# A change to a kernel

A Trainium2 kernel in Tile. Each change is traced through the code before it is run; then its result is given, and at the end why.

## The inputs

From the reference program:

~~~python
D_MODEL = 1024
BATCH = 1
SEQ = 512
DEPTH = 1
CONF_DIM = D_MODEL
CONF_KERNEL = 31
SSM_EXPAND = 2
SSM_INNER = SSM_EXPAND * D_MODEL
SSM_HEAD_DIM = 64
SSM_HEADS = SSM_INNER // SSM_HEAD_DIM
SSM_GROUPS = 4
SSM_STATE = 128
SSM_CONV = 5
SSM_CHUNK = 128
SSM_CONV_CH = SSM_INNER + 2 * SSM_GROUPS * SSM_STATE
IN_SPLITS = (2 * CONF_DIM, SSM_INNER, SSM_INNER, SSM_GROUPS * SSM_STATE,
             SSM_GROUPS * SSM_STATE, SSM_HEADS, SSM_HEADS, D_MODEL, D_MODEL)
IN_COLS = sum(IN_SPLITS)
N_EXPERTS = 32
TOP_K = 4
D_FF = D_MODEL
SWIGLU_ALPHA = 1.702
SWIGLU_LIMIT = 7.0
MOE_BLOCK = 128
EPS = 1e-6
kernel_name = "hybrid_conformer_ssd_moe_encoder"
~~~

The reference program's inputs, by name, type and shape:

~~~text
x: float32 [1, 512, 1024]
c: float32 [1, 1024]
ada_w: float32 [1, 1024, 6144]
ada_b: float32 [1, 6144]
norm_mix_g: float32 [1, 1024]
w_in: float32 [1, 1024, 9280]
conf_dw_w: float32 [1, 31, 1024]
conf_dw_b: float32 [1, 1024]
conf_ln_g: float32 [1, 1024]
conf_ln_b: float32 [1, 1024]
conf_out_w: float32 [1, 1024, 1024]
conf_out_b: float32 [1, 1024]
ssm_conv_w: float32 [1, 5, 3072]
ssm_conv_b: float32 [1, 3072]
dt_bias_f: float32 [1, 32]
dt_bias_b: float32 [1, 32]
a_log_f: float32 [1, 32]
a_log_b: float32 [1, 32]
ssm_d: float32 [1, 32]
ssm_norm_g: float32 [1, 2048]
ssm_out_w: float32 [1, 2048, 1024]
w_o: float32 [1, 1024, 1024]
norm_ffn_g: float32 [1, 1024]
router_w: float32 [1, 1024, 32]
router_b: float32 [1, 32]
w_gu: float32 [1, 32, 1024, 2048]
b_gu: float32 [1, 32, 2048]
w_down: float32 [1, 32, 1024, 1024]
b_down: float32 [1, 32, 1024]
final_ada_w: float32 [1024, 2048]
final_ada_b: float32 [2048]
final_norm_g: float32 [1024]
~~~

## The kernel

This version passes the check below. Parts that the changes do not touch are left out, as marked.

~~~python
import math
from contextlib import ExitStack
import concourse.bass as bass
import concourse.tile as tile
from concourse import mybir
from concourse._compat import with_exitstack
F32 = mybir.dt.float32
F32R = mybir.dt.float32r
BF16 = mybir.dt.bfloat16
I32 = mybir.dt.int32
U32 = mybir.dt.uint32
AF = mybir.ActivationFunctionType
ALU = mybir.AluOpType
PSUM = bass.MemoryType.PSUM
DRAM = bass.MemoryType.DRAM
P = 128
T = 512
NT = T // P
D = 1024
KT = D // P
HEADS = 32
HD = 64
NG = 4
HG = HEADS // NG
CONF_K = 31
SSM_K = 5
NE = 32
TOPK = 4
DFF = 1024
EPS = 1e-6
ALPHA = 1.702
LIMIT = 7.0
C_CONF_A, C_CONF_G, C_Z, C_XS, C_B, C_C, C_DT, C_GC, C_GS = (
    0, 1024, 2048, 4096, 6144, 6656, 7168, 7232, 8256)
@with_exitstack
def encoder_layer_kernel(ctx: ExitStack, tc: tile.TileContext, a, out):
    nc = tc.nc
    V, S, G, PE = nc.vector, nc.scalar, nc.gpsimd, nc.tensor
    const = ctx.enter_context(tc.tile_pool(name="const", bufs=1))
    dram = ctx.enter_context(tc.tile_pool(name="dram", bufs=1, space=DRAM))
    def rows_to_all(ap):
        n = ap.shape[-1]
        return bass.AP(tensor=ap.tensor, offset=ap.offset, ap=[[0, P], [1, n]])
    ones = const.tile([P, P], F32, name="ones")
    V.memset(ones, 1.0)
    ident = const.tile([P, P], F32, name="ident")
    upper = const.tile([P, P], F32, name="upper")
    lower = const.tile([P, P], F32, name="lower")
    G.affine_select(out=upper, in_=ones, pattern=[[1, P]], base=0, channel_multiplier=-1,
                    compare_op=ALU.is_ge, fill=0.0)
    G.affine_select(out=lower, in_=ones, pattern=[[-1, P]], base=0, channel_multiplier=1,
                    compare_op=ALU.is_ge, fill=0.0)
    V.tensor_mul(ident, upper, lower)
    mhalf = const.tile([P, NT], F32, name="mhalf")
    V.memset(mhalf, -0.5)
    sel = const.tile([2 * HEADS, HEADS], F32R, name="sel")
    V.tensor_add(sel, ident[:2 * HEADS, :HEADS], ident[:2 * HEADS, HEADS:2 * HEADS])
    selw = const.tile([P, HEADS], F32, name="selw")
# ... lines 59 to 62 left out
    dconst = dense.enter_context(tc.tile_pool(name="dconst", bufs=1))
    onesd = dconst.tile([P, P], F32, name="onesd")
    V.memset(onesd, 1.0 / D)
    ps = dense.enter_context(tc.tile_pool(name="ps", bufs=1, space=PSUM, reuse_waits="tile"))
    wp = dense.enter_context(tc.tile_pool(name="wp", bufs=1, reuse_waits="tile"))
    sb = dense.enter_context(tc.tile_pool(name="sb", bufs=1, reuse_waits="tile"))
    sb1 = dense.enter_context(tc.tile_pool(name="sb1", bufs=1, reuse_waits="tile"))
    sb0 = start.enter_context(tc.tile_pool(name="sb0", bufs=1, reuse_waits="tile", side="right"))
    def bank(tag, name, shape=(P, T)):
        bufs = {"mm": 3, "arg": 1, "cv": 1, "ss": 3}[tag]
        return ps.tile(list(shape), F32, tag=tag, bufs=bufs, name=name)
    NWRAW, NWS = 2, 3
    nsplit = [0]
    def wload(src, dims, name):
        raw = wp.tile([P] + dims, F32, tag="raw", bufs=NWRAW, name=name + "_raw")
        nc.sync.dma_start(raw, src)
        return raw, dims, name
    def wsplit(loaded):
        raw, dims, name = loaded
        hi = wp.tile([P] + dims, F32R, tag="hi", bufs=NWS, name=name + "_hi")
        lo = wp.tile([P] + dims, F32R, tag="lo", bufs=NWS, name=name + "_lo")
        S.copy(hi, raw)
        nsplit[0] += 1
        (G if nsplit[0] % 2 == 0 else V).tensor_sub(lo, raw, hi.bitcast(F32))
        return hi, lo
# ... lines 88 to 90 left out
    def group_tiles(g):
        return ([("B", g), ("C", g)] + [("X", 4 * g + j) for j in range(4)] + [("Z", 4 * g + j) for j in range(4)])
# ... lines 93 to 95 left out
    def weave(x, y):
        out_, x, y = [], list(x), list(y)
        while x or y:
            if x:
                out_.append(x.pop(0))
            if y:
                out_.append(y.pop(0))
        return out_
# ... lines 104 to 107 left out
        tiles = group_tiles(g)
# ... lines 109 to 113 left out
    def src_of(t):
        kind, i = t
        if kind == "co":
            return w_co[:, :, i * P:(i + 1) * P], [KT, P]
        if kind in ("so", "sp"):
            return w_so[:, 0 if kind == "so" else 1, :, i * P:(i + 1) * P], [KT, P]
        if kind == "dt":
            return w_in[:, :, C_DT:C_DT + 2 * HEADS], [KT, 2 * HEADS]
        c0 = {"a": C_CONF_A, "g": C_CONF_G, "X": C_XS, "Z": C_Z, "B": C_B, "C": C_C, "gc": C_GC, "gs": C_GS}[kind]
        return w_in[:, :, c0 + i * P:c0 + (i + 1) * P], [KT, P]
    loaded, parts, halves, ypart, hpart = {}, {}, {}, {}, {}
    def do_load(n):
        if n < len(seq) and n not in loaded and n not in parts:
            src, dims = src_of(seq[n])
            loaded[n] = wload(src, dims, f"w{seq[n][0]}{seq[n][1]}")
    def do_split(n):
        if n < len(seq) and n not in parts:
            parts[n] = wsplit(loaded.pop(n))
    cin = sb0.tile([KT, P], F32, name="cin")
    nc.sync.dma_start(cin, a["c"][0].rearrange("(k p) -> k p", p=P))
    xt = sb0.tile([P, NT, D], F32, name="xt")
    ada_w, ada_b = a["ada_w"][0], a["ada_b"][0]
    prm0 = sb0.tile([3 * KT, P], F32, name="prm0")
# ... lines 137 to 141 left out
    for q in range(2):
        for h in range(2):
            for k in range(KT):
                raw = sb0.tile([P, T], F32, tag="araw", bufs=8, name=f"ada{q}{h}_{k}")
# ... lines 146 to 150 left out
    cact = sb0.tile([KT, P], F32, name="cact")
    S.activation(cact, cin, AF.Tanh, scale=0.5)
# ... lines 153 to 157 left out
    cT = const.tile([P, KT], F32, name="cT")
    V.tensor_copy(cT, pc[:, :KT])
    pm0 = dconst.tile([P, 3 * KT], F32, name="pm0")
    V.tensor_copy(pm0, pc[:, 32:56])
    V.tensor_scalar(pm0[:, 2 * KT:], pm0[:, 2 * KT:], 1.0, None, ALU.add)
    ssq = sb0.tile([P, NT], F32, name="ssq")
    rstd = sb0.tile([P, NT], F32, name="rstd")
    junk = sb0.tile([P, D], F32, name="junk")
    for tt in range(NT):
        S.activation(junk, xt[:, tt, :], AF.Square, accum_out=ssq[:, tt:tt + 1])
    S.activation(rstd, ssq, AF.Copy, bias=EPS, scale=1.0 / D)
# ... lines 169 to 172 left out
    for k in range(KT):
        pt = bank("mm", f"xT{k}")
        for tt in range(NT):
            PE.transpose(pt[:, tt * P:(tt + 1) * P], xt[:, tt, k * P:(k + 1) * P], ident)
        xT = sb0.tile([P, T], F32, name=f"xTs{k}")
# ... lines 178 to 181 left out
    uh = [sb.tile([P, T], F32R, tag="U", bufs=16, name=f"uh{k}") for k in range(KT)]
    ul = [sb.tile([P, T], F32R, tag="U", bufs=16, name=f"ul{k}") for k in range(KT)]
    KH = KT // 2
    def u_half(q):
        accs = [sb0.tile([P, T], F32, tag="acc", bufs=4, name=f"acc{q}{h}") for h in range(2)]
# ... lines 187 to 194 left out
        sh1 = const.tile([P, KH], F32, name=f"sh1{q}")
        sg1 = const.tile([P, KH], F32, name=f"sg1{q}")
# ... lines 197 to 206 left out
    def product_part(n, ks, pt):
        t = seq[n]
        hi, lo = parts[n]
        if t[0] == "dt":
            pt = pt[:2 * HEADS]
        for k in ks:
            rh, rl = (hpart[k] if t[0] == "co" else ypart[k] if t[0] == "so" else ypart[KT + k] if t[0] == "sp"
                      else (uh[k], ul[k]))
            PE.matmul(pt, hi[:, k, :], rh, start=(k == 0 and t[0] != "sp"), stop=False)
            PE.matmul(pt, hi[:, k, :], rl, start=False, stop=False)
            PE.matmul(pt, lo[:, k, :], rh, start=False, stop=(k == KT - 1 and t[0] != "so"))
        return pt
# ... lines 219 to 226 left out
    prm1 = sb0.tile([NP1, D], F32, name="prm1")
# ... lines 228 to 230 left out
    prm2 = sb0.tile([6, 3072], F32, name="prm2")
    nc.gpsimd.dma_start(prm2[0:5, :], a["ssm_conv_w"][0])
    nc.gpsimd.dma_start(prm2[5:6, :], a["ssm_conv_b"][0][None, :])
    prm3 = sb0.tile([16, P], F32, name="prm3")
    nc.gpsimd.dma_start(prm3, a["ssm_norm_g"][0].rearrange("(k p) -> k p", p=P))
    dtb = dconst.tile([P, 2, HEADS], F32, name="dtb")
    alog = dconst.tile([P, 2, HEADS], F32, name="alog")
    drow = dconst.tile([P, HEADS], F32, name="drow")
# ... lines 239 to 243 left out
    c2 = dconst.tile([P, 24, 6], F32, name="c2")
# ... lines 245 to 248 left out
    ssm_ng = dconst.tile([P, 16], F32, name="ssm_ng")
    S.copy(ssm_ng, pp[:, 160:176])
    pp = bank("ss", "pp1")
    c1 = dconst.tile([P, KT, NP1], F32, name="c1")
# ... lines 253 to 259 left out
    sbs = mixer.enter_context(tc.tile_pool(name="sbs", bufs=1, reuse_waits="tile", side="right"))
    shared = {"th", "HC", "m1", "lnsum", "lnmu", "araw", "adacc"}
    HCB, DMB = 8, 3
    def w512(tag, bufs, name, dt_=F32):
        return (sb1 if tag in shared else sbs).tile([P, T], dt_, tag=tag, bufs=bufs, name=name)
    def small(name, tag=None):
        return sbs.tile([P, NT, 2, HEADS], F32, tag=tag or name, bufs=2 if tag else 1, name=name)
    def bc4(t):
        return t[:, None].to_broadcast([P, NT, 2, HEADS])
    aneg = sbs.tile([P, 2, HEADS], F32, name="aneg")
    dt, dta, cdec, eA, wst, ddt = (small(n) for n in ("dt", "dta", "cdec", "eA", "wst", "ddt"))
    rsrc = [sbs.tile([64, T], F32, name=f"rsrc{d}") for d in range(2)]
    rcol = [sbs.tile([P, T], F32R, name=f"rcol{d}") for d in range(2)]
    rrow = [[sbs.tile([P, 4, P], F32R, name=f"rrow{j}{d}") for d in range(2)] for j in range(2)]
# ... lines 274 to 325 left out
    def conv5(ps_in, ct):
        acc = w512("cv5", 2, f"v{ct}")
        S.activation(acc, ps_in, AF.Identity, scale=c2[:, ct, 2:3], bias=c2[:, ct, 5:6])
        for k in (0, 1, 3, 4):
            s = k - SSM_K // 2
            lo_, hi_ = max(0, -s), T - max(0, s)
            V.scalar_tensor_tensor(acc[:, lo_:hi_], ps_in[:, lo_ + s:hi_ + s], c2[:, ct, k:k + 1],
                                   acc[:, lo_:hi_], ALU.mult, ALU.add)
        return acc
    def silu2(dst, half):
        t = w512("th", 2, "th")
        S.activation(t, half, AF.Tanh)
        V.scalar_tensor_tensor(dst, t, 1.0, half, ALU.add, ALU.mult)
    def transposes(src, name):
        pt = bank("mm", name)
        for c in range(NT):
            PE.transpose(pt[:, c * P:(c + 1) * P], src[:, c * P:(c + 1) * P], ident)
        return pt, pt.rearrange("p (c n) -> p c n", c=NT)
    grp, gates, merged, tl = {}, {}, [], {}
    hcs, m1s = {}, {}
    m1_d = dram.tile([KT, P, T], F32, name="m1_d")
    gs_d = dram.tile([KT, P, T], F32, name="gs_d")
    ysT_d = dram.tile([16, P, T], F32, name="ysT_d")
    def group(g):
        if g not in grp:
            grp[g] = dict(
                bT=w512("bT", 2, f"bT{g}"), cT=w512("cT", 2, f"cT{g}"),
                btm=sbs.tile([P, NT, P], F32, tag="btm", bufs=2, name=f"btm{g}"),
                x=sbs.tile([P, NT, T], F32, tag="XZ", bufs=3, name=f"xtm{g}"))
        return grp[g]
    def post(t, pt):
        kind, i = t
# ... lines 358 to 365 left out
        elif kind in ("B", "C"):
# ... lines 367 to 382 left out
        elif kind == "Z":
# ... lines 384 to 387 left out
            if j == 0:
                g["z"] = sbs.tile([P, NT, T], F32, tag="XZ", bufs=3, name=f"z{i // 4}")
# ... lines 390 to 415 left out
        elif kind == "co":
# ... lines 417 to 421 left out
            h_, l_ = (tl["mg"].tile([P, T], F32R, tag="Y", bufs=16, name=f"m{j}{i}") for j in "hl")
# ... lines 423 to 426 left out
    def head8(t, c, d, h0):
        return t[:, c, d, h0:h0 + HG, None].to_broadcast([P, HG, HD])
    def v8(t):
        return t.rearrange("p (h e) -> p h e", h=HG)
    def ssd(g):
# ... lines 432 to 434 left out
        H = {}
        todo = [(0, 0), (1, 3), (0, 1), (1, 2), (0, 2), (1, 1)]
        prev = {0: None, 1: None}
        def weighted(d, c):
            xw = w512("xw", 2, f"xw{g}{d}{c}")
            G.tensor_mul(v8(xw), v8(xtm[:, c, :]), head8(wst, c, d, h0))
            return xw
# ... lines 442 to 462 left out
        def args(c, half):
# ... lines 464 to 477 left out
            dm = sbs.tile([P, 4, P], F32, tag="dm", bufs=DMB, name=f"dm{g}{c}{half}")
# ... lines 479 to 485 left out
        def begin(c):
            cs = slice(c * P, (c + 1) * P)
            pcb = bank("ss", f"cb{g}{c}")
            PE.matmul(pcb[:, :P], bT[:, cs], cTt[:, cs], start=True, stop=True)
            cb = sbs.tile([P, P], F32, tag="cb", bufs=2, name=f"cb{g}{c}")
            S.copy(cb, pcb[:, :P])
            cbd = sbs.tile([P, 1], F32, tag="cbd", bufs=2, name=f"cbd{g}{c}")
            cbj = sbs.tile([P, P], F32, tag="cbj", bufs=1, name=f"cbj{g}{c}")
            V.scalar_tensor_tensor(cbj, cb, 1.0, ident, ALU.mult, ALU.mult, accum_out=cbd)
            deff = sbs.tile([P, HG], F32, tag="deff", bufs=2, name=f"deff{g}{c}")
            V.scalar_tensor_tensor(deff, dt[:, c, 1, h0:h0 + HG], cbd, drow[:, h0:h0 + HG], ALU.mult, ALU.add)
            return cb, deff
        def carried(c, deff):
            acc = w512("yacc", 2, f"yacc{g}{c}")
            G.tensor_mul(v8(acc), v8(xtm[:, c, :]), deff[:, :, None].to_broadcast([P, HG, HD]))
            cs = slice(c * P, (c + 1) * P)
            for d in (0, 1):
                if (d, c) in H:
                    po = bank("ss", f"po{g}{c}{d}")
                    PE.matmul(po, cTt[:, cs], H[d, c], start=True, stop=True)
                    t1 = w512("t1", 2, f"t1{g}{c}{d}")
                    V.tensor_mul(v8(t1), v8(po), head8(eA, c, d, h0))
                    G.tensor_add(acc, acc, t1)
            return acc
        def masked(dm, cb):
            G.tensor_mul(dm, dm, cb[:, None, :].to_broadcast([P, 4, P]))
        def product(c, half, dm, py):
            for i in range(4):
                h = 4 * half + i
                PE.matmul(py[:, h * HD:(h + 1) * HD], dm[:, i, :], xtm[:, c, h * HD:(h + 1) * HD],
                          start=True, stop=True)
        def gated(c, acc, py):
            z = q["z"]
            V.tensor_add(acc, acc, py)
            V.tensor_mul(acc, acc, z[:, c, :])
            sq = sbs.tile([P, 1], F32, tag="sq", bufs=2, name=f"sq{g}{c}")
            yj = w512("t1", 2, f"yj{g}{c}")
            S.activation(yj, acc, AF.Square, accum_out=sq)
            S.activation(sq, sq, AF.Copy, bias=4 * EPS, scale=1.0 / T)
            G.tensor_tensor(sq, sq, mhalf[:, 0:1], ALU.pow)
            S.activation(acc, acc, AF.Copy, scale=sq)
        def out_(c, acc):
            cs = slice(c * P, (c + 1) * P)
            pt = bank("ss", f"yT{g}{c}")
            for j in range(4):
                PE.transpose(pt[:, j * P:(j + 1) * P], acc[:, j * P:(j + 1) * P], ident)
            yT = w512("yT", 1, f"yT{g}{c}")
            S.copy(yT, pt)
            nc.sync.dma_start(ysT_d[4 * g:4 * g + 4, :, cs].rearrange("k p t -> p k t"),
                              yT.rearrange("p (k t) -> p k t", k=4))
# ... lines 536 to 574 left out
    def conf_norm():
# ... lines 576 to 582 left out
        PE.matmul(pm, onesd, sm, start=True, stop=True)
# ... lines 584 to 604 left out
        rs4 = sb1.tile([P, NT], F32, name="lnrs4")
# ... lines 606 to 617 left out
        for i in range(KT):
# ... lines 619 to 622 left out
            x1_, x2_ = (tl["hp"].tile([P, T], F32R, name=f"ht{j}{i}") for j in "hl")
# ... lines 624 to 627 left out
    ada_d = dram.tile([48, P], F32, name="ada_d")
    adac = sb1.tile([P, 48], F32, name="adac")
# ... lines 630 to 632 left out
        def columns(i, h, acc):
            pt = bank("ss", f"ada{i}{h}")
            for j in range(4):
                PE.matmul(pt[:, j:j + 1], acc[:, j * P:(j + 1) * P], ones[:, 0:1], start=True, stop=True)
            V.tensor_copy(adac[:, 8 * i + 4 * h:8 * i + 4 * h + 4], pt[:, 0:4])
# ... lines 638 to 669 left out
        pt = bank("ss", "adaT")
# ... lines 671 to 674 left out
    def y_parts(k):
        yr = w512("araw", 3, f"yr{k}")
        nc.sync.dma_start(yr, ysT_d[k])
        if k < KT:
            h_, l_ = (tl["mg"].tile([P, T], F32R, tag="Y", bufs=16, name=f"y{j}{k}") for j in "hl")
        else:
            h_, l_ = (sb.tile([P, T], F32R, tag="U", bufs=16, name=f"y{j}{k}") for j in "hl")
        S.activation(h_, yr, AF.Copy, scale=ssm_ng[:, k:k + 1])
        V.scalar_tensor_tensor(l_, yr, ssm_ng[:, k:k + 1], h_.bitcast(F32), ALU.mult, ALU.subtract)
        ypart[k] = (h_, l_)
    def product_of(n):
        t = seq[n]
        if n in early:
            return product_part(n, range(KH, KT), early.pop(n))
        if t[0] == "sp":
            pt = halves.pop(t[1])
        else:
            pt = bank("mm", f"p{t[0]}{t[1]}")
        if t[0] == "so":
            halves[t[1]] = pt
        return product_part(n, range(KT), pt)
    def open_tail():
        tl["g2"] = tl["keep"].tile([P, D], F32, name="row_g2")
        tl["sc"] = sc = tl_stack.enter_context(tc.tile_pool(name="tlc", bufs=1, reuse_waits="tile", side="right"))
        for nm in ("g1", "gv", "sh2"):
            tl[nm] = sc.tile([P, D], F32, name="row_" + nm)
        for nm, i in (("g1", 0), ("sh2", 1), ("gv", 2), ("g2", 3)):
            nc.sync.dma_start(tl[nm], rows_to_all(ada_d[8 * i:8 * i + 8, :].rearrange("a b -> (a b)")))
        g_ = sc.tile([P, D], F32, tag="vtm", bufs=2, name="g_")
        nc.sync.dma_start(g_, rows_to_all(a["norm_ffn_g"][0]))
        V.scalar_tensor_tensor(tl["gv"], tl["gv"], 1.0, g_, ALU.add, ALU.mult)
        V.tensor_scalar(tl["g1"], tl["g1"], 0.5, None, ALU.mult)
    def open_router():
        sc = tl["sc"]
        rw = sc.tile([P, KT, NE], F32, name="rw")
        nc.sync.dma_start(rw, a["router_w"][0].rearrange("(k p) e -> p k e", p=P))
        rb = sc.tile([P, NE], F32, name="rb")
        nc.sync.dma_start(rb, rows_to_all(a["router_b"][0]))
        rr_ = sc.tile([3 * KT, P], F32, tag="rr", bufs=1, name="rrows")
        nc.sync.dma_start(rr_[0:2 * KT], ada_d[8:24, :])
        nc.sync.dma_start(rr_[2 * KT:], a["norm_ffn_g"][0].rearrange("(k p) -> k p", p=P))
        pt = ob("rcols")
        PE.transpose(pt[:, 0:3 * KT], rr_, ident[:3 * KT, :3 * KT])
        rc = sc.tile([P, 3, KT], F32, name="rc")
        V.tensor_copy(rc.rearrange("p j k -> p (j k)"), pt[:, 0:3 * KT])
        V.scalar_tensor_tensor(rc[:, 1], rc[:, 1], 1.0, rc[:, 2], ALU.add, ALU.mult)
        pt = ob("rshift")
# ... lines 722 to 728 left out
    WOE = 2
    def load_wo():
        k = len(wo_load)
        raw = wr.tile([P, D], F32, tag="wraw", bufs=3, name=f"wraw{k}")
        wo_load.append((nc.sync.dma_start(raw, a["w_o"][0, k * P:(k + 1) * P, :]), raw))
    def split_wo():
        k = len(wo)
        raw = wo_load[k][1]
        hi = (wr if k < WOE else wl).tile([P, D], F32R, name=f"woh{k}")
        lo = (wr if k < WOE else wl).tile([P, D], F32R, name=f"wol{k}")
        S.copy(hi, raw)
        V.tensor_sub(lo, raw, hi.bitcast(F32))
        wo.append((hi, lo))
# ... lines 742 to 746 left out
    slot = 0
# ... lines 748 to 773 left out
    def ada_rate(n):
        if "keep" in tl:
            return NADA[2] if "taps" in tl else 0
        return NADA[0] if ADA0 < n < ADA1 else NADA[1] if n > ADA2 else 0
    while n < len(seq):
        t = seq[n]
        if t == ("gs", SSD_END):
# ... lines 781 to 785 left out
            tl["keep"] = ctx.enter_context(tc.tile_pool(name="keep", bufs=1, reuse_waits="tile", side="right"))
            tl["mg"] = tl_mg.enter_context(tc.tile_pool(name="mg", bufs=1, reuse_waits="tile", side="right"))
            wr = tl_mg.enter_context(tc.tile_pool(name="wr", bufs=1, reuse_waits="tile", side="right"))
            tl["hp"] = tl_hp.enter_context(tc.tile_pool(name="hp", bufs=1, reuse_waits="tile", side="right"))
# ... lines 790 to 812 left out
        pt = product_of(n)
# ... lines 814 to 828 left out
    NRAW, NEARLY, NHL, HK = 7, 6, 4, 2
    NS, ND, NSMALL, NOVR = 2, 2, 16, 24
    NB, HB, FIXED = NE + ND, P // 2, 100
    NLARGE = NE - NS - NSMALL
# ... lines 833 to 835 left out
    ovr = keep.tile([1, 2 * NOVR + 2], I32, name="ovr")
    osel = keep.tile([2 * NE, NOVR], F32R, name="osel")
    selb = keep.tile([2 * NE, NB], F32R, name="selb")
    expb = keep.tile([1, NB], I32, name="expb")
    w_0 = keep.tile([P, NS], F32, name="w_0")
    toks_0 = keep.tile([P, NS], I32, name="toks_0")
    w_b = keep.tile([P, NB], F32, name="w_b")
    toks_b = keep.tile([P, NB], I32, name="toks_b")
    iota_e = keep.tile([P, NE], F32, name="iota_e")
    moe = ExitStack()
    mw = moe.enter_context(tc.tile_pool(name="mw", bufs=1, reuse_waits="tile"))
    scp = moe.enter_context(tc.tile_pool(name="scp", bufs=1, reuse_waits="tile"))
    tlps, tlw = ExitStack(), ExitStack()
    ps = tlps.enter_context(tc.tile_pool(name="tlps", bufs=1, space=PSUM, reuse_waits="tile"))
    wl = tlw.enter_context(tc.tile_pool(name="wl", bufs=1, reuse_waits="tile"))
    def ob(name):
        return ps.tile([P, T], F32, tag="o", bufs=3, name=name)
    def wa_(name):
        return ps.tile([P, T], F32, tag="wa", bufs=4, name=name)
    def wo_product(tt, n, ks, pt):
        ts_, cs = slice(tt * P, (tt + 1) * P), slice(n * T, (n + 1) * T)
        for k in ks:
            l, r = [m[:, ts_] for m in merged[k]], wo[k]
            PE.matmul(pt, l[0], r[0][:, cs], start=(k == 0), stop=False)
            PE.matmul(pt, l[1], r[0][:, cs], start=False, stop=False)
            PE.matmul(pt, l[0], r[1][:, cs], start=False, stop=(k == KT - 1))
    def load_x(tt):
        x1.append(x1p.tile([P, D], F32, tag="x1", bufs=X1B, name=f"x1_{tt}"))
        nc.sync.dma_start(x1[tt], a["x"][0, tt * P:(tt + 1) * P, :])
# ... lines 865 to 873 left out
    x1p = tl_stack.enter_context(tc.tile_pool(name="x1p", bufs=1, reuse_waits="tile", side="right"))
    su = scp.tile([P, P], BF16, name="su")
    sub_ = scp.tile([P, P], F32, name="sub_")
    V.tensor_sub(sub_, upper, ident)
    V.tensor_copy(su, sub_)
    ones_b = scp.tile([P, P], BF16, name="ones_b")
    V.memset(ones_b, 1.0)
    G.iota(iota_e, pattern=[[1, NE]], base=0, channel_multiplier=0, allow_small_or_imprecise_dtypes=True)
    zero_c = scp.tile([P, 1], F32, name="zero_c")
    V.memset(zero_c, 0.0)
    iota_r = scp.tile([P, P], F32, name="iota_r")
    G.iota(iota_r, pattern=[[1, P]], base=0, channel_multiplier=0, allow_small_or_imprecise_dtypes=True)
    rpos = scp.tile([P, NB], F32, name="rpos")
    def put(places_, first):
        places_ = list(places_)
        step = places_[1] - places_[0] if len(places_) > 1 else 1
        G.iota(rpos[:, places_[0]:places_[-1] + 1:step], pattern=[[1, len(places_)]], base=first, channel_multiplier=0,
               allow_small_or_imprecise_dtypes=True)
# ... lines 892 to 900 left out
    NONE = 2 * T
    tok = scp.tile([P, NT], I32, name="tok")
    G.iota(tok, pattern=[[P, NT]], base=0, channel_multiplier=1)
    tokm = scp.tile([P, NT], F32, name="tokm")
    V.tensor_copy(tokm, tok)
    V.tensor_scalar(tokm, tokm, float(-NONE), None, ALU.add)
    tab_d = dram.tile([(T + HB) * NE, 2], I32, name="tab_d")
    v_d = dram.tile([T, D], F32, name="v_d")
    y_d = dram.tile([T, D], F32, name="y_d")
# ... lines 910 to 921 left out
    pslot = ps.tile([P, T], F32, tag="slot", bufs=1, name="pslot")
    zero_b = scp.tile([P, P], BF16, name="zero_b")
# ... lines 924 to 926 left out
    def chain(tt):
        ts_ = slice(tt * P, (tt + 1) * P)
        def st(name, n, dt_=F32, bufs=2):
            return (scp if bufs == NT else sc).tile([P] + (n if isinstance(n, list) else [n]), dt_, tag=name, bufs=bufs,
                                                    name=f"{name}{tt}")
        vT = st("vT", [KT, P], bufs=1)
        v = sc.tile([P, D], F32, tag="vtm", bufs=2, name=f"v{tt}")
        sq, sq2 = st("vsq", 1), st("vsq2", 2)
        def half(n, pt):
            cs = slice(n * T, (n + 1) * T)
            V.tensor_mul(pt, pt, tl["g1"][:, cs])
            V.tensor_add(x1[tt][:, cs], x1[tt][:, cs], pt)
            pt = ob(f"vT{tt}{n}")
            for k in range(4):
                PE.transpose(pt[:, k * P:(k + 1) * P], x1[tt][:, (4 * n + k) * P:(4 * n + k + 1) * P], ident)
            cp = S.copy(vT[:, 4 * n:4 * n + 4, :], pt.rearrange("p (k t) -> p k t", k=4))
            with tc.issue_after(cp.ins):
                S.activation(v[:, cs], x1[tt][:, cs], AF.Square, accum_out=sq2[:, n:n + 1])
# ... lines 945 to 960 left out
        S.activation(sq, sq, AF.Copy, bias=EPS, scale=1.0 / D)
# ... lines 962 to 975 left out
        V.max(out=mx, in_=lg)
        V.max_index(out=ix, in_max=mx, in_values=lg)
# ... lines 978 to 1003 left out
        V.tensor_reduce(out=rk, in_=oh, axis=mybir.AxisListType.X, op=ALU.add)
# ... lines 1005 to 1028 left out
    def go_on(tt, n):
        for _ in range(n):
            next(chains[tt])
# ... lines 1032 to 1044 left out
    def places():
        H = 2 * NE
        pplace = ps.tile([P, 2, T], F32, tag="dn", bufs=1, name="pplace")
        def pbk(name):
            return pplace[:, 1, :]
        work = ms.tile([P, D], F32, tag="hh", bufs=2, name="pwork")
        used = [360]
        def t1(name, n=1, rows_=H):
            used[0] += n
            return work[:rows_, used[0] - n:used[0]]
# ... lines 1055 to 1075 left out
        V.tensor_reduce(out=rank, in_=gt[:, NS:], axis=mybir.AxisListType.X, op=ALU.add)
# ... lines 1077 to 1086 left out
        for s_ in slots:
            pst = pbk("pst")
            PE.transpose(pst[:H, 0:P], s_, ident)
            t_ = ms.tile([H, P], F32, tag="hl", bufs=2, name=f"slotsT{len(sT)}")
# ... lines 1091 to 1101 left out
        su64 = ms.tile([H, 2, NE], F32, tag="hh", bufs=2, name="su64")
# ... lines 1103 to 1112 left out
        V.tensor_reduce(out=nb, in_=fl, axis=mybir.AxisListType.X, op=ALU.add)
# ... lines 1114 to 1141 left out
    def scatter_table():
        fill = ms.tile([P, (T + HB) * NE // P, 2], I32, tag="hy", bufs=3, name="fill")
        V.memset(fill[:, :, 0], NONE)
        V.memset(fill[:, :, 1], 0)
        nc.sync.dma_start(tab_d.rearrange("(p n) c -> p n c", p=P), fill)
        scats = []
        for tt in range(NT):
            for k in range(TOPK):
                scats.append(nc.gpsimd.indirect_dma_start(
                    out=tab_d, out_offset=bass.IndirectOffsetOnAxis(ap=dests[tt][:, k:k + 1], axis=0),
                    in_=ents[tt][:, k, :], in_offset=None))
        for n, s1 in enumerate(scats):
            for s2 in scats[:n]:
                tc.declare_no_dep(s1.ins, s2.ins, reason="rows of other assignments")
    ovr_d = dram.tile([2, NOVR], I32, name="ovr_d")
    regs = {}
    steps = [[p] + [NE + d for d in range(ND) if double_at[d] == p] for p in range(NE)]
    small = set(small_at) | set(range(NE, NB))
    def rows(b):
        return slice(0, HB if b in small else P)
    def expert(s):
        if s not in regs:
            regs[s] = nc.sync.value_load(expb[0:1, s:s + 1], min_val=0, max_val=NE - 1)
        return regs[s]
    def weights_of(s):
        if s < NS:
            return a["w_gu"][0, s], a["w_down"][0, s]
        e_ = expert(s)
        return (a["w_gu"][0][bass.ds(e_, 1)].rearrange("o p n -> (o p) n"),
                a["w_down"][0][bass.ds(e_, 1)].rearrange("o p n -> (o p) n"))
    chunks = []
    def mixed(s):
        return 0 < s < NE - 1 and len(steps[s]) == len(steps[s - 1]) == 1
    for s in range(NE + 1):
        gu_ = [("gu", s, k) for k in range(KT)] if s < NE else []
        dn_ = [("dn", s - 1, k) for k in range(4)] if s > 0 else []
        if mixed(s):
            chunks += gu_[0:4] + dn_[0:1] + gu_[4:6] + dn_[1:2] + gu_[6:] + dn_[2:]
        else:
# ... lines 1181 to 1184 left out
    def m_load(n, dma=nc.sync):
        if n >= len(chunks):
            return
        kind, s, k = chunks[n]
        wg, wd = weights_of(s)
        j = n % NRAW
        raw = (mw if j < NEARLY else mw2).tile([P, 2 * DFF], F32, tag=f"raw{j}", bufs=1, name=f"mr{n}")
        double = len(steps[s]) == 2
        if kind == "gu" and not double:
            last_load[0] = dma.dma_start(raw, wg[k * P:(k + 1) * P, :])
        elif kind == "gu":
            n_, kp = divmod(k, 4)
            for kk in range(2):
                r = (2 * kp + kk) * P
                nc.sync.dma_start(raw[:, kk * D:(kk + 1) * D].rearrange("p (h c) -> p h c", h=2),
                                  wg[r:r + P, :].rearrange("p (h m) -> p h m", h=2)[:, :, n_ * T:(n_ + 1) * T])
        elif not double:
            last_load[0] = nc.sync.dma_start(raw.rearrange("p (k n) -> p k n", k=2),
                              wd[2 * k * P:2 * (k + 1) * P, :].rearrange("(k p) n -> p k n", p=P))
        else:
            n_, kq = divmod(k, 2)
            nc.sync.dma_start(raw.rearrange("p (k n) -> p k n", k=4),
                              wd[4 * kq * P:4 * (kq + 1) * P, n_ * T:(n_ + 1) * T].rearrange("(k p) n -> p k n", p=P))
        raws[n] = raw
    with tc.issue_after(wo_load[-1][0].ins):
        for n in range(NEARLY):
            m_load(n)
    ms = mw2 = None
    slot = {}
    def m_split(n):
        if n >= len(chunks):
            return
        raw = raws.pop(n)
        hi = mh.tile([P, 2 * DFF], F32R, tag="hi", bufs=NHL, name=f"mh{n}")
        lo = mh.tile([P, 2 * DFF], F32R, tag="lo", bufs=NHL, name=f"ml{n}")
        S.copy(hi, raw)
        V.tensor_sub(lo, raw, hi.bitcast(F32))
        hls[n] = (hi, lo)
    order = [b for st_ in steps for b in st_]
    def gather_block(b, w_, tok_, sel_):
        if b in order:
            x_ = xg[order.index(b) % 2]
        else:
            x_ = ms.tile([P, D], F32, tag="sg", bufs=1, name="xo")
            V.memset(x_, 0.0)
        r = rows(b)
        x_ = x_[r]
        gathered.append(nc.gpsimd.indirect_dma_start(
            out=x_, out_offset=None, in_=v_d, in_offset=bass.IndirectOffsetOnAxis(ap=tok_[r], axis=0),
            bounds_check=T - 1, oob_is_err=False))
        slot[b] = dict(w=w_[r], tok=tok_[r], sel=sel_, x=x_)
    def gather(s):
        if s >= NE:
            return
        for b in steps[s]:
            if b < NS:
                gather_block(b, w_0[:, b:b + 1], toks_0[:, b:b + 1], sel[:, b:b + 1])
            else:
                gather_block(b, w_b[:, b:b + 1], toks_b[:, b:b + 1], selb[:, b:b + 1])
    def two_parts(src, name, b, scale=None):
        n = HB if b in small else P
        pt = ps.tile([P, KT, P], F32, tag="tr", bufs=1, name="tr" + name)[:, :, :n]
        for k in range(KT):
            PE.transpose(pt[:, k, :], src[:, k * P:(k + 1) * P], ident[:n, :n])
        both = ms.tile([P, KT, P], F32R, tag=name + "h", bufs=2, name=name + "h")
        if b in small:
            hi, lo = both[:, :, :n], both[:, :, n:]
        else:
            hi, lo = both, ms.tile([P, KT, P], F32R, tag=name + "l", bufs=2, name=name + "l")
        if scale is None:
            S.copy(hi, pt)
            V.tensor_sub(lo, pt, hi.bitcast(F32))
        else:
            S.activation(hi, pt, AF.Copy, scale=scale)
            V.scalar_tensor_tensor(lo, pt, scale, hi.bitcast(F32), ALU.mult, ALU.subtract)
        return both if b in small else hi, lo
    def x_parts(s):
        if s < NE:
            for b in steps[s]:
                if b in small:
                    slot[b]["fold"] = f_ = folds[small_at.index(b) % 2 if b < NE else 2]
                    G.tensor_copy(f_[:HB, :HB], selb[:, b:b + 1].bitcast(F32).to_broadcast([H2, HB]))
                slot[b]["xT"] = two_parts(slot[b]["x"], "x", b)
    SILU_LIMIT = ALPHA * LIMIT / (1.0 + math.exp(-ALPHA * LIMIT))
    def act(b, gate, up, c0, n):
        q, r = slot[b], rows(b)
        if "h" not in q:
            q["h"] = ms.tile([P, DFF], F32, tag="hy", bufs=3, name=f"h{b}")[r]
        sg = ms.tile([P, DFF], F32, tag="sg", bufs=1, name=f"sg{b}")[r, c0:c0 + n]
        h = q["h"][:, c0:c0 + n]
        S.activation(sg, gate[r], AF.Silu, scale=ALPHA)
        V.tensor_scalar(h, up[r], LIMIT + 1.0, 1.0 - LIMIT, ALU.min, ALU.max)
        V.scalar_tensor_tensor(h, sg, SILU_LIMIT, h, ALU.min, ALU.mult)
    def h_parts(blocks):
        for b in blocks:
            slot[b]["hT"] = two_parts(slot[b].pop("h"), "h", b, 1.0 / ALPHA)
    def leave(b, cols, pd):
        q, r = slot[b], rows(b)
        if "y" not in q:
            q["y"] = ms.tile([P, D], F32, tag="hy", bufs=3, name=f"y{b}")[r]
        V.scalar_tensor_tensor(q["y"][:, cols], pd[r], q["w"], tl["g2"][r, cols], ALU.mult, ALU.mult)
    def scatter(b):
        q = slot.pop(b)
        nc.gpsimd.indirect_dma_start(out=y_d, out_offset=bass.IndirectOffsetOnAxis(ap=q["tok"], axis=0),
                                     in_=q["y"], in_offset=None, bounds_check=T - 1, oob_is_err=False,
                                     compute_op=ALU.add)
    def bias(pt, b, tab, cols):
        PE.matmul(pt, slot[b]["sel"].to_broadcast([2 * NE, P]), tab[:2 * NE, cols], start=False, stop=True)
    def three3(pt, l, r, k, w, cols, first):
        PE.matmul(pt, l[:, k, :], w[0][:, cols], start=first, stop=False)
        PE.matmul(pt, r[:, k, :], w[0][:, cols], start=False, stop=False)
        PE.matmul(pt, l[:, k, :], w[1][:, cols], start=False, stop=False)
    def two2(pt, l, k, w, cols, first):
        PE.matmul(pt, l[:, k, :], w[0][:, cols], start=first, stop=False)
        PE.matmul(pt, l[:, k, :], w[1][:, cols], start=False, stop=(k == KT - 1))
    def lower(pt, tab):
        S.copy(tab[HB:], pt[HB:])
    def folded(pt, b, tab):
        PE.matmul(pt, slot[b]["fold"], tab, start=False, stop=True, skip_group_check=True)
    def banks(tag, b):
        return ps.tile([P, 2, T], F32, tag=tag, bufs=1, name=f"{tag}_{b}")
    def flat(pt):
        return pt.rearrange("p j n -> p (j n)")
    def parts(b, src, k, pt, w, cols, first):
        if b in small:
            two2(pt, slot[b][src][0], k, w, cols, first)
        else:
            three3(pt, *slot[b][src], k, w, cols, first)
    pend, late = {}, []
    def act_small(b, gate, up, cols):
        for (pt, c0, n), at in zip(((gate, 0, D), (up, D, D)) if cols is None else
                                   ((gate, cols.start, T), (up, D + cols.start, T)), range(2)):
            for j in range(n // T):
                folded(pt[:, j * T:(j + 1) * T], b, bgu[:, c0 + j * T:c0 + (j + 1) * T])
        act(b, gate, up, 0 if cols is None else cols.start, D if cols is None else T)
    def out_small(b, pt, cols, last):
        for c0 in range(cols.start, cols.stop, T):
            folded(pt[:, c0 - cols.start:c0 - cols.start + T], b, bdn[:, c0:c0 + T])
            leave(b, slice(c0, c0 + T), pt[:, c0 - cols.start:c0 - cols.start + T])
        if last:
            scatter(b)
    def m_product(n, kind, blocks, k):
        w = hls.pop(n)
        b = blocks[0]
        if kind == "gu" and len(blocks) == 1:
            if k == 0:
                pend["gu"] = [banks(f"gu{i}", b) for i in range(2)]
            gate, up = (flat(x) for x in pend["gu"])
            for j in range(4):
                cs, pt = slice(j * T, (j + 1) * T), pend["gu"][j // 2][:, j % 2, :]
                parts(b, "xT", k, pt, w, cs, k == 0)
                if k == KT - 1 and b not in small:
                    bias(pt, b, bgu, cs)
            if k == KT - 1:
                if b in small:
                    lower(gate, bgu[:, 0:D])
                    lower(up, bgu[:, D:])
                    late.append(lambda: act_small(b, gate, up, None))
                else:
                    act(b, gate, up, 0, D)
        elif kind == "gu":
            n_, kp = divmod(k, 4)
            if kp == 0:
                pend["gu"] = [banks(tag, b_) for tag, b_ in zip(("dn", "gu0") if n_ else ("gu0", "gu1"), blocks)]
            for kk in range(2):
                for i, b_ in enumerate(blocks):
                    for h in range(2):
                        cs = slice(kk * D + h * T, kk * D + (h + 1) * T)
                        parts(b_, "xT", 2 * kp + kk, pend["gu"][i][:, h, :], w, cs, kp == 0 and kk == 0)
            if kp == 3:
                cols = slice(n_ * T, (n_ + 1) * T)
                (g1_, u1_), (g2_, u2_) = ([x[:, h, :] for h in range(2)] for x in pend["gu"])
                for h, pt in enumerate((g1_, u1_)):
                    bias(pt, b, bgu, slice(h * D + n_ * T, h * D + (n_ + 1) * T))
                act(b, g1_, u1_, n_ * T, T)
                for h, pt in enumerate((g2_, u2_)):
                    lower(pt, bgu[:, h * D + n_ * T:h * D + (n_ + 1) * T])
                late.append(lambda: act_small(blocks[1], g2_, u2_, cols))
        elif len(blocks) == 1:
            if k == 0:
                pend["dn"] = banks("gu0" if b == NE - 1 else "dn", b)
            for kk in range(2):
                for j in range(2):
                    cs = slice(kk * D + j * T, kk * D + (j + 1) * T)
                    parts(b, "hT", 2 * k + kk, pend["dn"][:, j, :], w, cs, k == 0 and kk == 0)
            if k == 3:
                pt = flat(pend["dn"])
                if b in small:
                    lower(pt, bdn)
                    out_small(b, pt, slice(0, D), True)
                else:
                    for j in range(2):
                        cs = slice(j * T, (j + 1) * T)
                        bias(pt[:, cs], b, bdn, cs)
                        leave(b, cs, pt[:, cs])
                    scatter(b)
        else:
            n_, kq = divmod(k, 2)
            if kq == 0:
                pend["dn"] = banks("gu1" if n_ else "dn", b)
            for kk in range(4):
                for i, b_ in enumerate(blocks):
                    parts(b_, "hT", 4 * kq + kk, pend["dn"][:, i, :], w, slice(kk * T, (kk + 1) * T), kq == 0 and kk == 0)
            if kq == 1:
                cs, (p1_, p2_) = slice(n_ * T, (n_ + 1) * T), [pend["dn"][:, i, :] for i in range(2)]
                bias(p1_, b, bdn, cs)
                leave(b, cs, p1_)
                if n_:
                    scatter(b)
                lower(p2_, bdn[:, cs])
                late.append(lambda: out_small(blocks[1], p2_, cs, n_ == 1))
    tlw.close()
    mw2 = moe.enter_context(tc.tile_pool(name="mw2", bufs=1, reuse_waits="tile"))
    xgp = moe.enter_context(tc.tile_pool(name="xgp", bufs=1, reuse_waits="tile"))
    xg = [xgp.tile([P, D], F32, name=f"xg{j}") for j in range(2)]
    for x_ in xg:
        G.memset(x_, 0.0)
    for n in range(NEARLY, NRAW):
        m_load(n)
    with tc.issue_after(last_load[0].ins):
        nc.sync.dma_start(v_d[(NT - 1) * P:, :], vs[-1])
    gather(0)
    gather(1)
    tl_stack.close()
    tl_mg.close()
    mh = moe.enter_context(tc.tile_pool(name="mh", bufs=1, reuse_waits="tile"))
    ms = moe.enter_context(tc.tile_pool(name="ms", bufs=1, reuse_waits="tile"))
    slots12 = ms.tile([P, 4 * NE], F32, name="slots12")
    S.copy(slots12, pslot[:, 0:4 * NE])
    slots = [slots12[:, 0:2 * NE], slots12[:, 2 * NE:]]
    tlps.close()
    ps = moe.enter_context(tc.tile_pool(name="mps", bufs=1, space=PSUM, reuse_waits="tile"))
    with tc.issue_after(routed.ins):
        m_split(0)
        x_parts(0)
        for n in range(1, NHL - 1):
            m_split(n)
# ... lines 1422 to 1424 left out
    bgu = ms.tile([P, 2 * DFF], F32R, name="bgu")
    bdn = ms.tile([P, D], F32R, name="bdn")
    folds = [ms.tile([P, P], F32R, name=f"fold{j}") for j in range(3)]
    for f_ in folds:
        G.memset(f_[:, HB:].bitcast(F32), 0.0)
        S.copy(f_[HB:, :HB], ident[HB:, HB:])
    biases = []
    for b_, src, more in ((bgu[:H2, 0:D], a["b_gu"][0][:, 0:D], 0.0), (bgu[:H2, D:], a["b_gu"][0][:, D:], 1.0),
                          (bdn[:H2], a["b_down"][0], 0.0)):
        raw = ms.tile([H2, D], F32, tag="hy", bufs=3, name="braw")
        for j in range(2):
            nc.gpsimd.dma_start(raw[j * NE:(j + 1) * NE, :], src)
        biases.append((b_, raw, more))
    def bias_table(b_, raw, more):
        if more:
            V.tensor_scalar(raw, raw, more, None, ALU.add)
        S.copy(b_, raw)
        V.tensor_sub(b_[NE:], raw[NE:], b_[NE:].bitcast(F32))
    def final_rows():
        for x_, nm, i in zip(xg, ("shf", "gf"), (4, 5)):
            tl[nm] = x_
            nc.sync.dma_start(x_, rows_to_all(ada_d[8 * i:8 * i + 8, :].rearrange("a b -> (a b)")))
        tl["g_"] = ms.tile([P, D], F32, tag="hy", bufs=3, name="gfin")
        nc.sync.dma_start(tl["g_"], rows_to_all(a["final_norm_g"]))
    for n, (kind, s, k) in enumerate(chunks):
# ... lines 1450 to 1454 left out
        if n == len(chunks) - 4:
            with tc.issue_after(last_load[0].ins):
                final_rows()
        m_split(n + NHL - 1)
        now, late[:] = list(late), []
        m_product(n, kind, steps[s], k)
        for f_ in now:
            f_()
        if s == 0 and kind == "gu" and k < KT - 1:
            next(placing, None)
            if k >= KT - 1 - len(biases):
                bias_table(*biases[k - KT + 1 + len(biases)])
        if kind == "gu" and k == (4 if s == 0 else 6 if mixed(s) else KT - 1):
            x_parts(s + 1)
        if kind == "gu" and k == KT - 1:
            gather(s + 2)
        if kind == "gu" and s > 0 and k == 1:
            h_parts(steps[s - 1])
        if kind == "dn" and s == NE - 2 and k == 3:
            h_parts(steps[s + 1])
    V.scalar_tensor_tensor(tl["gf"], tl["gf"], 1.0, tl["g_"], ALU.add, ALU.mult)
    with tc.For_i(0, n_any, 1):
        scatter_table()
    with tc.For_i(0, n_rest, 1) as b:
        er = ms.tile([1, 2], I32, tag="er", bufs=1, name="er")
# ... lines 1480 to 1482 left out
        os_ = ms.tile([2 * NE, 1], F32R, tag="os", bufs=1, name="os_")
        V.tensor_copy(os_, osel[:, bass.ds(b, 1)])
        t_ = ms.tile([P, 2], I32, tag="otab", bufs=1, name="otab")
        nc.sync.dma_start(t_, tab_d.rearrange("(r e) c -> r e c", e=NE)[bass.ds(r_, P), bass.ds(e_, 1), :]
                          .rearrange("r e c -> r (e c)"))
        regs[NE] = e_
        steps.append([NB])
        base = len(chunks)
        chunks.extend([("gu", NE, k) for k in range(KT)] + [("dn", NE, k) for k in range(4)])
        gather_block(NB, t_[:, 1:2].bitcast(F32), t_[:, 0:1], os_)
        for n in range(base, min(base + NRAW, len(chunks))):
# ... lines 1494 to 1497 left out
        for n in range(base, len(chunks)):
# ... lines 1499 to 1502 left out
            if n == base + KT - 1:
                h_parts([NB])
    fin = []
    for tt in range(NT):
        f12 = mw.tile([P, 2, D], F32, tag=f"raw{tt}", bufs=1, name=f"fin{tt}")
        f1, f2 = f12[:, 0, :], f12[:, 1, :]
        nc.sync.dma_start(f1, y_d[tt * P:(tt + 1) * P, :])
        sq = ms.tile([P, 1], F32, name=f"fsq{tt}")
        S.activation(f2, f1, AF.Square, accum_out=sq)
        S.activation(sq, sq, AF.Copy, bias=EPS, scale=1.0 / D)
        G.tensor_tensor(sq, sq, mhalf[:, 0:1], ALU.pow)
        V.scalar_tensor_tensor(f2, f1, sq, tl["gf"], ALU.mult, ALU.mult)
        fin.append(f2)
    for tt in range(NT):
        for n in range(2):
            cs = slice(n * T, (n + 1) * T)
            (G if tt == 0 else V).tensor_add(fin[tt][:, cs], fin[tt][:, cs], tl["shf"][:, cs])
        nc.sync.dma_start(out[0, tt * P:(tt + 1) * P, :], fin[tt])
    moe.close()
_INS = ['x', 'c', 'ada_w', 'ada_b', 'norm_mix_g', 'w_in', 'conf_dw_w', 'conf_dw_b', 'conf_ln_g', 'conf_ln_b', 'conf_out_w', 'conf_out_b', 'ssm_conv_w', 'ssm_conv_b', 'dt_bias_f', 'dt_bias_b', 'a_log_f', 'a_log_b', 'ssm_d', 'ssm_norm_g', 'ssm_out_w', 'w_o', 'norm_ffn_g', 'router_w', 'router_b', 'w_gu', 'b_gu', 'w_down', 'b_down', 'final_ada_w', 'final_ada_b', 'final_norm_g']
_OUTS = [((1, 512, 1024), 'float32')]
def kernel(**inputs):
    import numpy as _np
    import concourse.bacc as _bacc
    import concourse.tile as _tile
    from concourse import mybir as _mybir
# ... lines 1529 to 1531 left out
    for name in _INS:
        a = _np.ascontiguousarray(inputs[name])
        if a.dtype.kind in "iu":
            a = a.astype(_np.int64)
        arrays[f"in_{name}_dram"] = a
        args.append(nc.dram_tensor(f"in_{name}_dram", a.shape, _mybir.dt.from_np(a.dtype), kind="ExternalInput").ap())
    for i, (shape, dtype) in enumerate(_OUTS):
        dt = _mybir.dt.from_np(_np.dtype(dtype))
        args.append(nc.dram_tensor(f"out_{i}_dram", shape, dt, kind="ExternalOutput").ap())
# ... lines 1541 to 1546 left out
~~~

## The check

Each version is built for the chip and then run in the instruction-level simulator with its race detector on. The run must end, and the outputs must be finite and agree with the reference within bounds. A version can fail by a data race, a semaphore race, a deadlock, NaN or inf, wrong values, a read of memory that it has not written, or a refusal by the build. The simulator fills memory that was never written with NaN and refuses most reads of bytes that still belong to an earlier tile. Tile gives a tile its slot at its first write; tiles of one tag take their slots in the order in which the code first writes them, while other ready work may be reordered; a deadlock over slots is found when the kernel is built.

## Change 1, to the kernel above

~~~diff
--- before.py
+++ after.py
@@ -1,5 +1,5 @@
 import math
-from contextlib import ExitStack
+from contextlib import ExitStack, contextmanager
 import concourse.bass as bass
 import concourse.tile as tile
 from concourse import mybir
@@ -1211,14 +1211,21 @@
             m_load(n)
     ms = mw2 = None
     slot = {}
+    last_of = {}
+    @contextmanager
+    def queued():
+        with ExitStack() as st_:
+            for i in last_of.values():
+                st_.enter_context(tc.issue_after(i.ins))
+            yield
     def m_split(n):
         if n >= len(chunks):
             return
         raw = raws.pop(n)
         hi = mh.tile([P, 2 * DFF], F32R, tag="hi", bufs=NHL, name=f"mh{n}")
         lo = mh.tile([P, 2 * DFF], F32R, tag="lo", bufs=NHL, name=f"ml{n}")
-        S.copy(hi, raw)
-        V.tensor_sub(lo, raw, hi.bitcast(F32))
+        last_of["ACT"] = S.copy(hi, raw)
+        last_of["DVE"] = V.tensor_sub(lo, raw, hi.bitcast(F32))
         hls[n] = (hi, lo)
     order = [b for st_ in steps for b in st_]
     def gather_block(b, w_, tok_, sel_):
@@ -1293,10 +1300,10 @@
     def three3(pt, l, r, k, w, cols, first):
         PE.matmul(pt, l[:, k, :], w[0][:, cols], start=first, stop=False)
         PE.matmul(pt, r[:, k, :], w[0][:, cols], start=False, stop=False)
-        PE.matmul(pt, l[:, k, :], w[1][:, cols], start=False, stop=False)
+        last_of["PE"] = PE.matmul(pt, l[:, k, :], w[1][:, cols], start=False, stop=False)
     def two2(pt, l, k, w, cols, first):
         PE.matmul(pt, l[:, k, :], w[0][:, cols], start=first, stop=False)
-        PE.matmul(pt, l[:, k, :], w[1][:, cols], start=False, stop=(k == KT - 1))
+        last_of["PE"] = PE.matmul(pt, l[:, k, :], w[1][:, cols], start=False, stop=(k == KT - 1))
     def lower(pt, tab):
         S.copy(tab[HB:], pt[HB:])
     def folded(pt, b, tab):
@@ -1337,11 +1344,13 @@
                     bias(pt, b, bgu, cs)
             if k == KT - 1:
                 if b in small:
-                    lower(gate, bgu[:, 0:D])
-                    lower(up, bgu[:, D:])
+                    with queued():
+                        lower(gate, bgu[:, 0:D])
+                        lower(up, bgu[:, D:])
                     late.append(lambda: act_small(b, gate, up, None))
                 else:
-                    act(b, gate, up, 0, D)
+                    with queued():
+                        act(b, gate, up, 0, D)
         elif kind == "gu":
             n_, kp = divmod(k, 4)
             if kp == 0:
@@ -1370,13 +1379,15 @@
             if k == 3:
                 pt = flat(pend["dn"])
                 if b in small:
-                    lower(pt, bdn)
-                    out_small(b, pt, slice(0, D), True)
+                    with queued():
+                        lower(pt, bdn)
+                    late.append(lambda: out_small(b, pt, slice(0, D), True))
                 else:
                     for j in range(2):
                         cs = slice(j * T, (j + 1) * T)
                         bias(pt[:, cs], b, bdn, cs)
-                        leave(b, cs, pt[:, cs])
+                        with queued():
+                            leave(b, cs, pt[:, cs])
                     scatter(b)
         else:
             n_, kq = divmod(k, 2)
@@ -1458,20 +1469,25 @@
         m_split(n + NHL - 1)
         now, late[:] = list(late), []
         m_product(n, kind, steps[s], k)
-        for f_ in now:
-            f_()
+        with queued():
+            for f_ in now:
+                f_()
         if s == 0 and kind == "gu" and k < KT - 1:
             next(placing, None)
             if k >= KT - 1 - len(biases):
                 bias_table(*biases[k - KT + 1 + len(biases)])
-        if kind == "gu" and k == (4 if s == 0 else 6 if mixed(s) else KT - 1):
-            x_parts(s + 1)
-        if kind == "gu" and k == KT - 1:
-            gather(s + 2)
-        if kind == "gu" and s > 0 and k == 1:
-            h_parts(steps[s - 1])
-        if kind == "dn" and s == NE - 2 and k == 3:
-            h_parts(steps[s + 1])
+        with queued():
+            if kind == "gu" and k == (4 if s == 0 else 6 if mixed(s) else KT - 1):
+                x_parts(s + 1)
+            if kind == "gu" and k == KT - 1:
+                gather(s + 2)
+            if kind == "gu" and s > 0 and k == 1:
+                h_parts(steps[s - 1])
+            if kind == "dn" and s == NE - 2 and k == 3:
+                h_parts(steps[s + 1])
+    for f_ in late:
+        f_()
+    late.clear()
     V.scalar_tensor_tensor(tl["gf"], tl["gf"], 1.0, tl["g_"], ALU.add, ALU.mult)
     with tc.For_i(0, n_any, 1):
         scatter_table()
~~~

### Trace

1. Hunks in the diff's order.
 - Import: adds `contextmanager`.
 - `last_of` and `queued()`: a block whose instructions get a NoSync edge to the recorded instruction of their own engine. `m_split` records ACT (`S.copy(hi, raw)`) and DVE (`V.tensor_sub(lo, ...)`), tags "hi"/"lo".
 - `three3`, `two2`: record the last matmul as `last_of["PE"]`, in PSUM tags "gu0", "gu1" or "dn".
 - Single "gu", k = 7: `lower` or `act` inside `queued()`; tables `bgu`, tag "hy".
 - Single "dn", k = 3: a small block's `out_small` moves into `late`; a large block's `leave` is queued.
 - Main loop: late functions, `x_parts`, `gather` and `h_parts` run inside `queued()`.
 - After the loop: `late` is flushed and cleared.

2. Names and keys. `last_of` is empty only before the first split. `m_split(0)` runs before the main loop, and every `m_product` calls `parts` before its queued section, so "ACT", "DVE" and "PE" are filled. Entering several `issue_after` contexts on one ExitStack is ordinary Python. No operand, shape or memory changes, and no bytes are added.

3. Does the deferred lambda take the wrong `b` or `pt`? Both are locals of one `m_product` call and are not rebound after the append. `slot[b]` is popped only in `scatter(b)`, which moved with the lambda. The captured values are right.

4. Is `bdn[HB:]` overwritten before the deferred `folded(..., bdn)`? In a mixed step the chunks are gu0-3, dn0, gu4-5, dn1, gu6-7, dn2, dn3, and then gu0 of the next step. `lower(pt, bdn)` runs at dn3 and the fold at the next chunk. The next `lower` into `bdn` comes no earlier than a later k = 3, or k = 1 of a double step. The bias matmul reads rows 0 to 63 only (`tab[:2 * NE]`). The fold sees its own rows.

5. Is the fold matrix rewritten first? `x_parts` rewrites `folds[small_at.index(b) % 2]` at gu6 of a mixed step. The deferred call runs at gu0 of the next step, ahead of that step's gu6. In any iteration `for f_ in now` also precedes `x_parts` in code. Between dn3 and gu0 no `x_parts` is added.

6. Bank "dn" in mixed steps. Expert s-1 finishes at dn3 in period s, and its `out_small` is now traced after gu0 of s+1. The next `banks("dn", b)` is at dn0, after gu3. The gu0 product writes only "gu0" and "gu1". The recorded PE matmul therefore needs nothing from "dn", and this case closes.

7. Tag "hy" near the end. The chunk at `len(chunks) - 4` is dn0 of expert 31. `final_rows()` precedes the late calls there, so "gfin" can be first written before y of 30. The order is then h31, gfin, y30, y31 over three slots. h31 is released by `h_parts` at dn3 of 30. gfin holds one slot until the final `tl["gf"]` operation, which leaves two for y30 and y31. `for f_ in late: f_()` comes before that operation and before both dynamic loops. No cycle appears here.

8. Splits against the edges. At chunk n the recorded ACT and DVE instructions split chunk n+3. With NHL = 4 they need the "hi"/"lo" slots of chunk n-1, whose matmuls are already traced and not held by a late call of chunk n. `act`, placed after those splits, waits for nothing cyclic.

9. Double steps (two blocks). In the double "dn" branch, `pend["dn"] = banks("gu1" if n_ else "dn", b)`. By k:
 - k = 0, 1: n_ = 0, bank pair "dn".
 - k = 2, 3: n_ = 1, bank pair "gu1".
 At k = 3, `lower(p2_, bdn[:, cs])` is traced and `late.append(lambda: out_small(blocks[1], p2_, cs, n_ == 1))` keeps p2_, half of that "gu1" tile, for the next chunk.

10. Which chunk is next? The order for a step beside a double one is in lines 1181 to 1184, left out. The printed lines bound it. With double p, dn of p belongs to period p+1. It needs `slot[b]["hT"]`, made by `h_parts` at gu1. A single p+1 holds its own "gu1" tile from gu0 to `act` after gu7. The natural place for dn2 and dn3 is after gu7, so the following chunk is gu0 of p+2. This is an inference, since `double_at` is unseen too.

11. Trip gu0 of p+2, assumed single. `now` holds the `out_small` on p2_. `m_product` runs first: `pend["gu"] = [banks(f"gu{i}", b) for i in range(2)]`, with `bufs=1`. j = 0, 1 write "gu0". j = 2, 3 first-write a new "gu1" tile, which needs the old one released. The release needs all accessors of p2_, among them the late `folded(pt...)` on PE and `leave` on DVE. Before the change these carried no edge to the new product, so the folds could go ahead while the new "gu1" matmuls waited.

12. After the change the same late call is in `with queued():`. `last_of["PE"]` is then the last matmul of gu0, from `three3` or `two2` at j = 3, and that writes the new "gu1" tile. The chain is: fold on p2_ after the j = 3 matmul (NoSync edge); j = 3 matmul after the "gu1" slot is free; slot free after the fold and `leave` on p2_. It closes on itself. An edge on one engine is an order the scheduler must keep, so no reordering escapes it.

13. The new deferral can meet a similar spot. A small single step before a double one leaves `out_small` on tag "dn", while the double's second half takes `("dn", "gu0")` at k = 4. If dn3 is right before gu4, the new "dn" tile waits for a late call that is queued behind gu4's product. Its last matmul is on "gu0", so this cycle is less certain than step 12.

14. PSUM and engine rules. Late folds and leaves keep their data dependencies, and NoSync edges remove no waits, so no same-bank overlap becomes unordered. The Trainium skill ("PSUM — Partial Sum Buffer") says a matmul without `first_mm` adds where its bit is set. The deferred fold has `start=False`, and no new `start=True` reaches its "dn" bank between, so the sums stay right where the schedule exists.

15. Overflow loop. `steps.append([NB])` has one block, and `small` stops at NB - 1, so it takes the large branches and defers nothing. The printed part shows `late` empty on entry. Lines 1494 to 1502 are left out and are not judged.

16. Weighing. Values, names, fold matrices, "hy" slots and the final flush close. The one fault followed to a cycle is step 12: a `bufs=1` "gu1" slot against a PE order edge, met while the kernel is scheduled and before any value exists. It rests on the inferred chunk order after a double step. The forecast is a slot deadlock found at build. A pass remains possible if the hidden order puts another chunk between.

Verdict before the run: it deadlocks (chance of passing: 32 in 100).

### Result

The version deadlocked.

~~~text
DeadlockException: Deadlock detected!
Tile gu1_13_11043 (needed by I-11050, InstMatmult from kernel.py::1301) is waiting for a slot of tag 'gu1' of pool 'mps' (bufs=1); all of that tag's slots are held by gu1_11_10980.
Tile mh156_11063 (needed by I-11065, InstTensorCopy from kernel.py::1227) is waiting for a slot of tag 'hi' of pool 'mh' (bufs=4); all of that tag's slots are held by mh152_10946, mh153_10976, mh154_11006, mh155_11038.
Tile mr163_11142 (needed by I-11143, InstDMACopy from kernel.py::1202) is waiting for a slot of tag 'raw2' of pool 'mw' (bufs=1); all of that tag's slots are held by mr156_10974.
If the tiles on a line above must be live at the same time, raise bufs= for their tag or give some of them another tag.
  line 1557, in kernel: with _tile.TileContext(nc) as tc:
~~~

## Trying a fix

Step 12 found this fault. `gu1_13_11043`, wanted by matmul I-11050, is step 13's new pair. `gu1_11_10980` is held by double step 11's late `out_small`, queued behind that product. The `mh156` and `mr163` lines likely follow from it. The late PE edge must precede slot-taking matmuls near doubles.

~~~diff
--- before.py
+++ after.py
@@ -1469,8 +1469,13 @@
         m_split(n + NHL - 1)
         now, late[:] = list(late), []
+        before = last_of.get("PE")
         m_product(n, kind, steps[s], k)
+        newest = last_of["PE"]
+        if now and any(len(st_) == 2 for st_ in steps[max(s - 2, 0):s + 1]):
+            last_of["PE"] = before
         with queued():
             for f_ in now:
                 f_()
+        last_of["PE"] = newest
         if s == 0 and kind == "gu" and k < KT - 1:
             next(placing, None)
~~~

Near a double step the late folds now follow the previous chunk's last matmul, which waits for none of the slots that the new product takes. They can therefore free `gu1_11` before `gu1_13` is written. Elsewhere the edge stays. The ACT and DVE edges remain and need only splits whose slots finished matmuls free. A second cycle through the newly deferred single `out_small`, or through the left-out chunk order, is the main risk; a pass is likelier. Chance of passing: 77 in 100.

The patched version passed the check.

The run confirms that the deadlock is gone; the patched version was not run on a chip. The patch cures the fault, but near double steps it gives up holding late folds behind the current product. Its window also guards other chunks whose order is left out. The forecast's "the previous chunk's last matmul" is inexact: `bias(p1_, b, bdn, cs)` issues a later, unrecorded one.

## Why change 1 failed

The rule is that deferred work which must free a slot may not be ordered behind an instruction that needs that slot. It comes from `bufs=1` in `banks`, from the edges that `queued()` adds, and from the message. Before the change the same call was already deferred, but no edge tied its folds to the new product, so the scheduler could issue them first.

On a chip. The build stops while the instructions are being ordered, so no program exists and nothing reaches a chip.

The trace in hindsight. The forecast was right. Step 12 decided it, with step 11 naming the trip. Step 10 inferred the left-out chunk order, and the message's tile numbers bear it out: dn2 and dn3 of the double step come directly before gu0 two steps later. Step 11's assumption that the later step is single also holds, since `gu1_13` carries a first block's number. Step 13's second suspicion, a small single step before a double one on tag "dn", rests on the same unseen order. The patched version does not settle it: it keeps that deferral, but its window covers a double step's own chunks and would move that PE edge back too.

To carry over. When order edges are added that queue deferred work behind the latest matmul, check for each deferred call whether that matmul waits, directly or through other instructions, for a slot that the deferred call must first free, including slots of tags that another phase borrows.
